# A change to a kernel

A Trainium2 kernel in Tile. Each change is traced through the code before it is run; then its result is given, and at the end why.

## The inputs

From the reference program:

~~~python
D_MODEL = 1024
BATCH = 1
SEQ = 1024
DEPTH = 2
DEC_BATCH = 8
DEC_SEQ = 4
PAST_LEN = 4096
PAGE_SIZE = 128
HEAD_DIM = 128
N_DIL_HEADS = 4
DIL_GROUPS = ((128, 1), (512, 4), (2048, 16))
N_GROUPS = len(DIL_GROUPS)
DIL_SPAN = 128
ATT_WIDTH = N_DIL_HEADS * HEAD_DIM
N_CROSS_HEADS = 4
CROSS_WIDTH = N_CROSS_HEADS * HEAD_DIM
N_MEM = 256
ROT_DIM = HEAD_DIM // 4
ROPE_THETA = 500000.0
S5_WIDTH = ATT_WIDTH
S5_GROUP = 16
S5_GROUPS = S5_WIDTH // S5_GROUP
S5_STATE = 64
D_FF = 2816
CONV_W = 3
BLOCK = 128
EPS = 1e-6
NEG = -1e30
N_A_LAYERS = (DEPTH + 1) // 2
N_B_LAYERS = DEPTH // 2
QKV_WIDTH = 3 * N_GROUPS * ATT_WIDTH
IN_A = QKV_WIDTH + CROSS_WIDTH
IN_B = S5_WIDTH + CROSS_WIDTH
MIX_OUT = ATT_WIDTH + CROSS_WIDTH
SCALE = HEAD_DIM ** -0.5
kernel_name = 'dilated_s5_hybrid_decode_step'
~~~

The reference program's inputs, by name, type and shape:

~~~text
x_prompt: float32 [1, 1024, 1024]
x_sample: float32 [8, 4, 1024]
cache_win0_kv: float32 [1, 8, 128, 2, 4, 128]
cache_win1_kv: float32 [1, 8, 512, 2, 4, 128]
cache_win2_kv: float32 [1, 8, 2048, 2, 4, 128]
cache_mem_kv: float32 [2, 8, 256, 2, 4, 128]
state_s5: float32 [1, 8, 2, 32, 64]
state_ffn_conv: float32 [2, 8, 2, 5632]
mem_prompt: float32 [1, 256, 1024]
g_mix: float32 [2, 1024]
g_ffn: float32 [2, 1024]
w_in_a: float32 [1, 1024, 5120]
g_q_dil: float32 [1, 3, 128]
g_k_dil: float32 [1, 3, 128]
w_in_b: float32 [1, 1024, 1024]
s5_lam_re: float32 [1, 32, 64]
s5_lam_im: float32 [1, 32, 64]
s5_log_dt: float32 [1, 32]
s5_b_re: float32 [1, 32, 64, 16]
s5_b_im: float32 [1, 32, 64, 16]
s5_c_re: float32 [1, 32, 16, 64]
s5_c_im: float32 [1, 32, 16, 64]
s5_d: float32 [1, 32, 16]
w_glu: float32 [1, 512, 512]
b_glu: float32 [1, 512]
g_mem: float32 [2, 1024]
w_mem_kv: float32 [2, 1024, 1024]
g_q_cross: float32 [2, 128]
g_k_cross: float32 [2, 128]
w_out: float32 [2, 1024, 1024]
w_up: float32 [2, 1024, 5632]
conv_w: float32 [2, 3, 5632]
conv_b: float32 [2, 5632]
w_down: float32 [2, 2816, 1024]
~~~

## The kernel

This version passes the check below. Parts that the changes do not touch are left out, as marked.

~~~python
import math
from collections import deque
from contextlib import ExitStack
import numpy as np
import concourse.bass as bass
import concourse.tile as tile
from concourse import mybir
F32 = mybir.dt.float32
F32R = mybir.dt.float32r
I32 = mybir.dt.int32
AF = mybir.ActivationFunctionType
ALU = mybir.AluOpType
AX = mybir.AxisListType
P = 128
# ... lines 15 to 52 left out
    same = (i[:, None] // 64) == (i[None, :] // 64)
# ... lines 54 to 94 left out
        self.dma, self.written, self.used, self.rings, self.held = {}, {}, {}, {}, set()
# ... lines 96 to 146 left out
                cost = 0.107 if turn else max(n * 4 / 2400 + 0.008, 0.107) + 0.03 if wide else max(n / 2400, 0.025) + 0.0025
            elif eng == "scalar":
                vecs = sum(hasattr(kw.get(x), "tensor") for x in ("scale", "bias", "accum_out"))
                cost = (0.051 if src.space == bass.MemoryType.PSUM else 0.094) + n * 0.833e-3 + 0.0935 * vecs
            elif eng == "gpsimd":
                cost = 0.147 + n * 2.105e-3
            else:
                k = max(n, src.free_size()) if op.startswith("reduce") else n
                vecs = any(hasattr(kw.get(x), "tensor") for x in ("scalar", "scalar1", "scalar2"))
                fast = op == "tensor_scalar" and all(a.space != bass.MemoryType.PSUM for a in ins + outs)
                cost = 0.065 + 0.065 * vecs + k * 1.04e-3 * (6 if op == "reciprocal" else 0.5 if fast else 1)
            end = self.t[eng] = start + cost
        for o in outs:
            lo, hi = self.span(o)
            w = self.written.setdefault(o.tensor.name, [])
            w[:] = [x for x in w if not (lo <= x[0] and x[1] <= hi)] + [(lo, hi, end, eng if op != "dma_start" else "dma")]
        for a in ins + outs:
            self.used[a.tensor.name] = max(self.used.get(a.tensor.name, 0.0), end)
class MeterEngine:
    OPS = ("matmul", "transpose", "dma_start", "activation", "copy", "square", "memset", "tensor_copy", "tensor_tensor",
           "tensor_scalar", "scalar_tensor_tensor", "tensor_tensor_scan", "tensor_tensor_reduce", "reduce_max", "reduce_sum", "reciprocal")
    def __init__(self, meter, name, engine):
        self.meter, self.name, self.engine = meter, name, engine
    def __getattr__(self, op):
        f = getattr(self.engine, op)
        if op not in self.OPS:
            return f
        def call(*args, **kw):
            self.meter.note(self.name, op, args, kw)
            return f(*args, **kw)
        return call
class Lane:
    def __init__(self):
        self.q, self.gate = deque(), ()
    def append(self, g):
        self.q.append(g)
    def __len__(self):
        return len(self.q)
    def step(self):
        try:
            g = next(self.q[0])
            self.gate = g if isinstance(g, tuple) else () if g is None else (g,)
        except StopIteration:
            self.q.popleft()
            self.gate = ()
    def has(self, what):
        return bool(self.gate) and self.gate[0] is what
    def side(self):
        return self.has(DVE) or self.has(ACT)
DVE, ACT, WAIT = "vector", "scalar", "wait"
class Kernel:
    def __init__(self, ctx, tc, I, O, dbg=None):
        self.m = Meter(tc.nc)
        self.tc, self.nc, self.I, self.O = tc, self.m, I, O
        self.cp = ctx.enter_context(tc.tile_pool(name="cp", bufs=1))
        self.sb = ctx.enter_context(tc.tile_pool(name="sb", bufs=1))
        self.dr = ctx.enter_context(tc.tile_pool(name="dr", bufs=1, space=bass.MemoryType.DRAM))
        self.psd = ctx.enter_context(tc.tile_pool(name="psd", bufs=PD, space=bass.MemoryType.PSUM))
        self.psm = ctx.enter_context(tc.tile_pool(name="psm", bufs=PM, space=bass.MemoryType.PSUM))
        self.uid = 0
        self.lanes = [Lane() for _ in range(14)]
        self.bulk = deque()
        self.bulk_at, self.bulk_on = 80.0, True
        self.xsp = [None] * 8
        self.wplan, self.wraw, self.wsp = [], {}, {}
        self.wi, self.wdeep, self.wlate = 0, 2, {}
        self.idle = False
    def _t(self, tag, shape, dt, bufs):
        self.uid += 1
        return self.sb.tile(list(shape), dt, tag=tag, name=f"{tag}{self.uid}", bufs=bufs)
    def A(self, shape=(P, 4, NT), dt=F32R):
        return self._t("A", shape, dt, 4)
# ... lines 219 to 231 stand in the diff
            t = self.psd.tile(list(shape), F32, tag="d", name=f"pd{self.uid}")
            self.m.bank("d", PD, t, hold)
        else:
            t = self.psm.tile(list(shape), F32, tag="m", name=f"pm{self.uid}")
            self.m.bank("m", PM, t, hold)
        return t
    def pd(self):
        while self.m.taken("d"):
            self.pump(True)
        self.uid += 1
        t = self.psd.tile([P, 512], F32, tag="d", name=f"pd{self.uid}")
        self.m.bank("d", PD, t)
        return t
    def c(self, name, lo=0, hi=None):
        o, w = COFF[name]
        return self.const[:, o + lo:o + (w if hi is None else hi)]
    def gate(self, lane):
        if lane.has(WAIT):
            return math.inf
        if lane.side():
            first = self.m.t[lane.gate[0]]
        else:
            first = self.m.bank_free("m", PM) if self.m.taken("m") < PM - 1 else math.inf
            if self.idle and self.m.taken("d") < PD - 1:
                first = min(first, self.m.bank_free("d", PD))
        return max(first, self.due(lane))
    def due(self, lane):
        return self.m.ready(lane.gate[lane.side():], lane.gate[0] if lane.side() else "tensor") if not lane.has(WAIT) else math.inf
    def pump(self, force=False):
        now, moved = self.m.t["tensor"] + 0.1, False
        self.wtick(now)
        for lane in sorted((x for x in self.lanes if len(x)), key=lambda x: (x is self.lanes[2], self.due(x))):
            if len(lane) and lane.has(WAIT):
                lane.step()
                moved |= not lane.has(WAIT)
            for _ in range(4):
                if not len(lane) or self.gate(lane) > now + 0.6 * (lane is self.lanes[2]):
                    break
                side = lane.side()
                lane.step()
                moved = True
                if not side:
                    break
        if force and not moved:
            lanes = [x for x in self.lanes if len(x)]
            if lanes:
                min(lanes, key=lambda x: (self.gate(x), x in self.lanes[0:3:2], self.due(x))).step()
        if self.bulk and self.bulk_on and now > self.bulk_at:
            self.bulk_at = now + 24.0
            o, i = self.bulk.popleft()
            self.nc.sync.dma_start(out=o, in_=i)
    def rest(self, n):
        for _ in range(n):
            yield
    def drain(self, *which):
        self.until(lambda: not any(len(self.lanes[i]) for i in (which or range(len(self.lanes)))))
    def until(self, done):
        self.idle = True
        while not done():
            self.pump(True)
        self.idle = False
    def wload(self, i):
        if i >= len(self.wplan) or i in self.wraw or i in self.wsp:
            return
        aps = self.wplan[i]
        if not isinstance(aps, list):
            aps = [aps]
        raw, k = self.B((P, sum(a.shape[1] for a in aps)) + tuple(aps[0].shape[2:])) if len(aps[0].shape) > 2 else self.B(aps[0].shape), 0
        for a in aps:
            self.nc.sync.dma_start(out=raw[:, k:k + a.shape[1]], in_=a)
            k += a.shape[1]
        self.wraw[i] = raw
    def whigh(self, i):
        raw = self.wraw.pop(i)
        hi, lo = self.B(raw.shape, F32R), self.B(raw.shape, F32R)
# ... lines 307 to 309 left out
    def wlow(self, i, eng=None):
        hi, lo = self.wsp[i]
        (eng or self.nc.vector).tensor_tensor(out=lo, in0=self.wlate.pop(i), in1=hi.bitcast(F32), op=ALU.subtract)
# ... lines 313 to 338 left out
        mm(ps, wh, ah, start=start, stop=False)
        mm(ps, wh, al, start=False, stop=False)
        mm(ps, wl, ah, start=False, stop=stop)
    def dense(self, kt, wat, aat, cgs=CG, along=False):
        if along:
            ps = [self.pd() for _ in cgs]
# ... lines 345 to 360 left out
        ps = self.dense(kt, lambda k: (hi[:, k, :], lo[:, k, :]), aat, cgs, along)
        self.pump()
        return ps
    def rstd_small(self, ssq, shape, inv_n, n=P):
        nc = self.nc
        v, t = (self.T(shape)[:n] for _ in range(2))
        b = self.T(shape, I32)[:n]
        r = self.T(shape)[:n]
        stt = nc.vector.scalar_tensor_tensor
# ... lines 370 to 372 left out
        for _ in range(3):
            nc.vector.tensor_tensor(out=t, in0=y, in1=y, op=ALU.mult)
            stt(out=t, in0=t, scalar=-0.5, in1=v, op0=ALU.mult, op1=ALU.mult)
            stt(out=r, in0=t, scalar=1.5, in1=y, op0=ALU.add, op1=ALU.mult)
# ... lines 377 to 380 left out
    def rowcast(self, ap1d, n=P):
        return ap1d.unsqueeze(0).to_broadcast([n, ap1d.shape[0]])
    def setup(self):
        nc, I = self.nc, self.I
# ... lines 385 to 389 left out
        nc, I = self.nc, self.I
# ... lines 391 to 396 left out
        ps = self.pm()
# ... lines 398 to 414 left out
    def mem_load(self):
        mt = [self.B((P, D)) for _ in range(2)]
# ... lines 417 to 419 left out
    def mem_prep(self, l, mt):
# ... lines 421 to 424 left out
        else:
            b = [self.B((P, 4, 256), F32R) for _ in range(4)]
            hl = self.memhl = lambda j, k: b[j * 2 + k // 4][:, k % 4, :]
        for k in range(8):
# ... lines 429 to 434 left out
            nc.vector.scalar_tensor_tensor(out=hl(1, k), in0=ps, scalar=self.g_mem(l, k), in1=hl(0, k).bitcast(F32), op0=ALU.mult, op1=ALU.subtract)
    def mem_norm(self, mt):
        nc = self.nc
        ss = self.T((P, 2))
# ... lines 439 to 446 left out
    def mem_kv(self, l):
        nc = self.nc
        hl = self.memhl
        kv = [self.B((P, D)) for _ in range(2)]
        kmt = self.B((P, 4, 256))
        out = self.O["p_mem"][l, 0].rearrange("m s h d -> m s (h d)")
        for hf in range(2):
            ps = [self.pd() for _ in range(2)]
# ... lines 455 to 472 left out
    def mem_keys(self, l, kv, kmt, out):
# ... lines 474 to 476 left out
        gk, ss = self.M(), self.T((P, 2, 4))
        nc.gpsimd.dma_start(out=gk, in_=self.rowcast(self.I["g_k_cross"][l]))
        for r in range(2):
            yield DVE, kv[r][:, :512]
            junk = self.M()
# ... lines 482 to 505 left out
    def start(self):
        nc, I = self.nc, self.I
# ... lines 508 to 517 left out
        self.xa = [self.L((P, 4, NT)) for _ in range(2)]
        self.x = [self.xa[k // 4][:, k % 4, :] for k in range(8)]
        self.xss = self.T((P, 9))
        nc.vector.memset(self.xss, 1.0)
        self.xsd, self.xsds = self.B(), 0
        for _ in gains:
# ... lines 524 to 545 left out
    def x_turn(self):
        nc = self.nc
        for _ in range(2):
# ... lines 549 to 580 left out
    def x_norm(self):
        nc = self.nc
        for g in range(3):
# ... lines 584 to 588 left out
            for j in range(3):
                dgs.append(self.M())
                nc.vector.tensor_scalar(out=dgs[j], in0=self.ident, scalar1=rs[:, j:j + 1], scalar2=None, op0=ALU.mult)
            yield tuple(dgs)
# ... lines 593 to 599 left out
    def x_scale(self):
        nc = self.nc
        hi, lo = self.h0
        for j in range(2):
            hi[j], lo[j] = self.A(), self.A()
            for g, (c0, n) in enumerate(CG):
# ... lines 606 to 608 left out
                for k in range(5):
# ... lines 610 to 616 left out
                    if prev is not None:
                        (nc.gpsimd if k < 4 else nc.vector).tensor_tensor(out=prev[0], in0=prev[1], in1=prev[2].bitcast(F32), op=ALU.subtract)
# ... lines 619 to 627 left out
    def split_to(self, src, hi, lo):
        self.nc.scalar.copy(out=hi, in_=src)
        self.nc.vector.tensor_tensor(out=lo, in0=src, in1=hi.bitcast(F32), op=ALU.subtract)
    def norm_dense(self, g, cgs, evac):
# ... lines 632 to 634 left out
        rs = self.T((P, 9))
# ... lines 636 to 640 left out
        def diag(i):
            for x, c, n in tokens(i):
                dgs[x] = self.M()
# ... lines 644 to 649 left out
        def scale(i):
            c0, n = CG[i]
            prev = None
            for k in range(9):
# ... lines 654 to 660 left out
                if prev is not None:
                    (nc.vector if k % 4 == 3 else nc.gpsimd).tensor_tensor(out=prev[0], in0=prev[1], in1=prev[2].bitcast(F32), op=ALU.subtract)
# ... lines 663 to 695 left out
        ws = [self.wnext(False, nc.gpsimd) for _ in range(2)]
        self.wdeep = 0
        for i in range(3):
# ... lines 699 to 706 left out
            ps = [self.pd() for _ in range(2)]
# ... lines 708 to 719 left out
    def spill_x(self, k):
        self.xsp[k] = self.dr.tile([P, NT], F32, name=f"xsp{self.uid}_{k}")
# ... lines 722 to 726 left out
    def residual(self, m, ps, last, spill=False):
# ... lines 728 to 748 left out
    def cross_evac(self, l, h, ps, q, qs, sqs):
        nc = self.nc
        sq = [self.S((P, 256)) for _ in range(4)]
# ... lines 752 to 763 left out
    def cross_scale(self, sq, a, done):
        nc = self.nc
        yield tuple(sq)
        ps = self.pm((P, 8, 64))
# ... lines 768 to 773 left out
    def cross_p(self, h, b0, q, a, done, kmt, kv, dst):
# ... lines 775 to 779 left out
        for st in range(b0, b0 + 5):
# ... lines 781 to 786 left out
            if st < b0 + 4:
                yield DVE, ps[:, :256]
                mx, nb, sm, rc = (self.T((P, 1)) for _ in range(4))
# ... lines 790 to 792 left out
            if st < b0 + 4:
                w = self.S((P, 256))
# ... lines 795 to 798 left out
            if st < b0 + 4:
# ... lines 800 to 807 left out
                t = self.S((P, 2, P))
# ... lines 809 to 813 left out
    def cross_s(self, l, qs, sqs, dst, ring_of, lane=None):
        nc = self.nc
        ps = self.pm((P, 8, 64))
# ... lines 817 to 819 left out
        a = self.T((P, 1))
        nc.vector.tensor_scalar(out=a, in0=rs, scalar1=SCALE, scalar2=None, op0=ALU.mult)
        yield ACT, a
        ssum, o = self.T((P, 8)), self.M()
# ... lines 824 to 830 left out
        def half(e):
            for s in range(2):
                fetch(e, s)
            for b in range(e, NB, ways):
# ... lines 835 to 852 left out
                mx, nb = self.T((P, 1)), self.T((P, 1))
# ... lines 854 to 857 left out
                w = self.S((P, 256))
# ... lines 859 to 865 left out
                t = self.S((P, 2, P))
# ... lines 867 to 887 left out
        st, rc = self.T((P, 1)), self.T((P, 1))
# ... lines 889 to 894 left out
        o2 = self.M()
# ... lines 896 to 902 left out
    def rope(self, x, nb, n, cos, sin):
        nc = self.nc
        xv = x[:, :, 0:32].rearrange("p b (h f) -> p b h f", h=2)
        t1, t2 = self.S((P, nb, 2, 16))[:n], self.S((P, nb, 2, 16))[:n]
        cb = cos.unsqueeze(2).to_broadcast([n, nb, 2, 16])
# ... lines 908 to 910 left out
        nc.vector.tensor_tensor(out=xv[:, :, 0, :], in0=t1[:, :, 0, :], in1=t2[:, :, 0, :], op=ALU.subtract)
        nc.vector.tensor_tensor(out=xv[:, :, 1, :], in0=t1[:, :, 1, :], in1=t2[:, :, 1, :], op=ALU.add)
    def group_consts(self):
        nc, I = self.nc, self.I
# ... lines 915 to 931 left out
    def attn(self, g, h, f, rt, gb):
# ... lines 933 to 939 left out
        def normed(ts, gain):
            ss = self.T((P, 2, 8))
            for s, t in enumerate(ts):
                for hf in range(2):
                    yield t[:, hf * 4:hf * 4 + 4, :]
                    for i in range(hf * 4, hf * 4 + 4):
                        nc.scalar.activation(out=self.M(), in_=t[:, i, :], func=AF.Square, accum_out=ss[:, s, i:i + 1])
# ... lines 947 to 984 left out
    def scores(self, g, h, part, qT, kT, vt):
# ... lines 986 to 990 left out
        for j in (part, part + 2):
            blocks = [(e, 2 * j + e, 0 if two(2 * j + e) else P) for e in range(2)]
            s, o = self.pm((P, 2, 256), True), self.S((P, 2, 130))
# ... lines 994 to 997 left out
            nb, w = self.T((P, 2)), [self.S((P, 256)) for _ in range(2)]
# ... lines 999 to 1006 left out
            yield tuple(w)
            p2, t = self.pm((P, 2, 2, P), True), [self.S((P, 2, P)) for _ in range(2)]
# ... lines 1009 to 1016 left out
            yield tuple(t)
# ... lines 1018 to 1061 left out
    def split(self, src, hi, lo):
# ... lines 1063 to 1066 left out
        eng.tensor_tensor(out=lo, in0=src, in1=hi.bitcast(F32), op=ALU.subtract)
    def combine(self, row, x01, x2):
        nc = self.nc
        xs = (x01[:, 0], x01[:, 1], x2)
        mx, den, rc = self.T((P, 4)), self.T((P, 4)), self.T((P, 4))
        f, fs = self.T((P, 3, 4)), self.T((P, 3, 4))
        tt = nc.vector.tensor_tensor
        tt(out=mx, in0=xs[0][:, :, 128], in1=xs[1][:, :, 128], op=ALU.max)
        tt(out=mx, in0=mx, in1=xs[2][:, :, 128], op=ALU.max)
        for g in range(3):
            tt(out=f[:, g, :], in0=xs[g][:, :, 128], in1=mx, op=ALU.subtract)
# ... lines 1078 to 1082 left out
        tt(out=den, in0=fs[:, 0, :], in1=fs[:, 1, :], op=ALU.add)
        tt(out=den, in0=den, in1=fs[:, 2, :], op=ALU.add)
        nc.vector.reciprocal(out=rc, in_=den)
        tt(out=f, in0=f, in1=rc.unsqueeze(1).to_broadcast([P, 3, 4]), op=ALU.mult)
        yield DVE
        for g in range(3):
            x = xs[g][:, :, 0:P]
            nc.gpsimd.tensor_tensor(out=x, in0=x, in1=f[:, g, :].unsqueeze(2).to_broadcast([P, 4, P]), op=ALU.mult)
# ... lines 1091 to 1095 left out
        ps = self.pm((P, 4, P), True)
# ... lines 1097 to 1101 left out
    def swa_init(self):
# ... lines 1103 to 1109 left out
        self.sw_m, self.sw_s = self.T((P, 16)), self.T((P, 16))
        self.nring, self.sw_ready, self.sw_done = 0, 0, 0
    def swa_prep(self, g, h, sm, gb):
        nc, I = self.nc, self.I
# ... lines 1114 to 1117 left out
        ps = self.pm((P, 4, P))
        st, sv = self.S((NSM, 2, P)), self.M((NSM, P))
# ... lines 1120 to 1123 left out
        ro = self.T((NSM, 2, 16))
        nc.gpsimd.dma_start(out=ro, in_=I["rope_s"].rearrange("p (a f) -> p a f", a=2))
        yield DVE, st, ro
        ss = self.T((P, 2))[:NSM]
        for s in range(2):
            self.sumsq(ss[:, s:s + 1], st[:, s, :], self.M()[:NSM])
# ... lines 1130 to 1133 left out
        self.rope(st, 2, NSM, ro[:, 0].unsqueeze(1).to_broadcast([NSM, 2, 16]), ro[:, 1].unsqueeze(1).to_broadcast([NSM, 2, 16]))
# ... lines 1135 to 1139 left out
        for s, t in enumerate(self.reps[self.sw_ready % 2]):
            nc.gpsimd.dma_start(out=t.rearrange("p a d -> p (a d)"),
                                in_=sc[s].rearrange("(b t) d -> b (t d)", t=4).unsqueeze(1).to_broadcast([NB, 16, 512]))
# ... lines 1143 to 1145 left out
    def swa(self, g, h):
        nc, I = self.nc, self.I
# ... lines 1148 to 1171 left out
        mk, sco = self.T((P, 48)), self.T((P, 12, 4))
# ... lines 1173 to 1189 left out
        for idx, (s, ci) in enumerate(order):
# ... lines 1191 to 1194 left out
            if s == 1 and ci == 0:
                sf = sco[:, :J]
                nc.vector.tensor_tensor(out=sf, in0=sf, in1=mk[:, :J * 4].rearrange("p (j t) -> p j t", t=4), op=ALU.add)
                mg, sg = self.T((P, 4)), self.T((P, 4))
                mo, so = self.sw_m[:, x0:x1], self.sw_s[:, x0:x1]
                nc.vector.reduce_max(out=mg, in_=sf.rearrange("p j t -> p t j"), axis=AX.X)
                if g > 0:
                    al = self.T((P, 4))
                    nc.vector.tensor_tensor(out=mg, in0=mo, in1=mg, op=ALU.max)
                    nc.vector.tensor_tensor(out=al, in0=mo, in1=mg, op=ALU.subtract)
                    nc.scalar.activation(out=al, in_=al, func=AF.Exp, scale=SCALE)
                nc.vector.tensor_copy(out=mo, in_=mg)
                nc.vector.tensor_tensor(out=sf, in0=sf, in1=mg.unsqueeze(1).to_broadcast([P, J, 4]), op=ALU.subtract)
# ... lines 1208 to 1215 left out
            for pi, (sl, j, t, new) in enumerate(pairs(ci)):
                x = ((ks, vs)[s] if new else cur)[:, sl, :]
                if s == 0:
                    nc.vector.tensor_tensor_reduce(out=self.M(), in0=x, in1=q[:, t, :], scale=1.0, scalar=0.0,
# ... lines 1220 to 1227 left out
    def swa_final(self, j, dst):
# ... lines 1229 to 1232 left out
        ps = self.pm((P, 4, P))
        self.nc.tensor.transpose(ps[:8, 0, :], self.sw_m[:, j * 8:j * 8 + 8], self.ident)
        self.nc.tensor.transpose(ps[:8, 1, :], self.sw_s[:, j * 8:j * 8 + 8], self.ident)
        mt, stt = self.M((8, P)), self.M((8, P))
        nc.scalar.copy(out=mt, in_=ps[:8, 0, :])
        nc.scalar.copy(out=stt, in_=ps[:8, 1, :])
        yield DVE, mt, stt
        mx, den, rc = (self.T((8, 8)) for _ in range(3))
        mv = mt.rearrange("x (b q) -> x b q", q=16)
        sv = stt.rearrange("x (b q) -> x b q", q=16)
        nc.vector.reduce_max(out=mx, in_=mv, axis=AX.X)
        nc.vector.tensor_tensor(out=mv, in0=mv, in1=mx.unsqueeze(2).to_broadcast([8, 8, 16]), op=ALU.subtract)
        yield ACT, mt
        nc.scalar.activation(out=mt, in_=mt, func=AF.Exp, scale=SCALE)
        yield DVE, mt
        nc.vector.tensor_tensor(out=sv, in0=mv, in1=sv, op=ALU.mult)
        nc.vector.reduce_sum(out=den, in_=sv, axis=AX.X)
        nc.vector.reciprocal(out=rc, in_=den)
        nc.vector.tensor_tensor(out=mv, in0=mv, in1=rc.unsqueeze(2).to_broadcast([8, 8, 16]), op=ALU.mult)
        yield mt
        ps = self.pm()
        self.nc.tensor.transpose(ps[:, :8], mt, self.ident[:8, :8])
        wn = self.T((P, 8))
        nc.vector.tensor_copy(out=wn, in_=ps[:, :8])
        yield DVE, wn
        for x in range(8):
            nc.vector.tensor_scalar(out=ov[:, x, :], in0=ov[:, x, :], scalar1=wn[:, x:x + 1], scalar2=None, op0=ALU.mult)
        yield ov
        ps = self.pm((P, 8, 64))
        for x in range(8):
            nc.tensor.matmul(ps[:, x, :], ov[:, x, :], self.c("bones"), start=True, stop=True)
        for a in range(2):
            hs, ls = (dst[:, e, a, NPR:].rearrange("p (b t) -> p t b", t=4) for e in range(2))
            src = ps[:, a * 4:a * 4 + 4, 0:8]
            nc.scalar.copy(out=hs, in_=src)
            nc.vector.tensor_tensor(out=ls, in0=src, in1=hs.bitcast(F32), op=ALU.subtract)
        if j:
            self.ov = self.ring = self.reps = self.sw_m = self.sw_s = None
        self.sw_split = j + 1
    def exp_exact(self, out, x, z):
        nc = self.nc
        ts, stt = nc.vector.tensor_scalar, nc.vector.scalar_tensor_tensor
        xc, n, r, p = z(), z(), z(), z()
        ts(out=xc, in0=x, scalar1=-87.0, scalar2=88.0, op0=ALU.max, op1=ALU.min)
        ts(out=n, in0=xc, scalar1=1.0 / math.log(2.0), scalar2=12582912.0, op0=ALU.mult, op1=ALU.add)
        ts(out=n, in0=n, scalar1=-12582912.0, scalar2=None, op0=ALU.add)
        stt(out=r, in0=n, scalar=-0.693359375, in1=xc, op0=ALU.mult, op1=ALU.add)
        stt(out=r, in0=n, scalar=2.12194440e-4, in1=r, op0=ALU.mult, op1=ALU.add)
        ts(out=p, in0=r, scalar1=1.0 / 40320, scalar2=None, op0=ALU.mult)
        for f in (5040, 720, 120, 24, 6, 2, 1):
            stt(out=p, in0=p, scalar=1.0 / f, in1=r, op0=ALU.add, op1=ALU.mult)
        b = self.T((P, 16), I32)
        ts(out=b, in0=n, scalar1=127.0, scalar2=8388608.0, op0=ALU.add, op1=ALU.mult)
        stt(out=out, in0=p, scalar=1.0, in1=b.bitcast(F32), op0=ALU.add, op1=ALU.mult)
    def sin_of(self, out, th, turn, z):
        nc = self.nc
        ts, stt = nc.vector.tensor_scalar, nc.vector.scalar_tensor_tensor
        n, m, r = z(), z(), z()
        ts(out=n, in0=th, scalar1=1.0 / (2 * math.pi), scalar2=turn, op0=ALU.mult, op1=ALU.add)
        ts(out=n, in0=n, scalar1=12582912.0, scalar2=None, op0=ALU.add)
        ts(out=n, in0=n, scalar1=-12582912.0, scalar2=None, op0=ALU.add)
        c1, c2 = 6.28125, 0.0019350051879882812
        c3 = 2 * math.pi - c1 - c2
        stt(out=r, in0=n, scalar=-c1, in1=th, op0=ALU.mult, op1=ALU.add)
        stt(out=r, in0=n, scalar=-c2, in1=r, op0=ALU.mult, op1=ALU.add)
        stt(out=r, in0=n, scalar=-c3, in1=r, op0=ALU.mult, op1=ALU.add)
        ts(out=r, in0=r, scalar1=2 * math.pi * turn, scalar2=None, op0=ALU.add)
        ts(out=r, in0=r, scalar1=-3.1415925, scalar2=3.1415925, op0=ALU.max, op1=ALU.min)
        nc.scalar.activation(out=out, in_=r, func=AF.Sin)
    def s5_phases(self, mag, co, si):
        nc = self.nc
        tt = nc.vector.tensor_tensor
# ... lines 1305 to 1311 stand in the diff
            tt(out=u, in0=r, in1=r, op=ALU.mult)
            tt(out=v, in0=i, in1=i, op=ALU.mult)
            tt(out=u, in0=u, in1=v, op=ALU.add)
            nc.vector.tensor_scalar(out=u, in0=u, scalar1=-0.5, scalar2=1.5, op0=ALU.mult, op1=ALU.add)
            tt(out=r, in0=r, in1=u, op=ALU.mult)
            tt(out=i, in0=i, in1=u, op=ALU.mult)
        def times(ro, io, r, i, r1, i1, n):
            r1, i1 = (t.unsqueeze(2).to_broadcast([P, 16, n]) for t in (r1, i1))
            u, v = s1[:, :, :n], s2[:, :, :n]
            tt(out=u, in0=r, in1=r1, op=ALU.mult)
            tt(out=v, in0=i, in1=i1, op=ALU.mult)
            tt(out=u, in0=u, in1=v, op=ALU.subtract)
            tt(out=v, in0=r, in1=i1, op=ALU.mult)
            tt(out=f[:, :, :n], in0=i, in1=r1, op=ALU.mult)
            tt(out=io, in0=v, in1=f[:, :, :n], op=ALU.add)
            nc.vector.tensor_copy(out=ro, in_=u)
            unit(ro, io, n)
        br, bi = b
        for w, r in ((co, br), (si, bi)):
            nc.vector.tensor_copy(out=r[:, :, 1], in_=w)
        x = br[:, :, 1:2], bi[:, :, 1:2]
        unit(*x, 1)
# ... lines 1334 to 1340 stand in the diff
                nc.vector.tensor_copy(out=r[:, :, 1], in_=br[:, :, 16])
                nc.vector.tensor_copy(out=i[:, :, 1], in_=bi[:, :, 16])
            n = 1
            while n < top:
                times(r[:, :, n + 1:2 * n + 1], i[:, :, n + 1:2 * n + 1], r[:, :, 1:n + 1], i[:, :, 1:n + 1], r[:, :, n], i[:, :, n], n)
                n *= 2
# ... lines 1347 to 1353 stand in the diff
            tt(out=o[:, 1], in0=ar, in1=xi, op=ALU.mult)
            tt(out=t[:, 1], in0=ai, in1=xr, op=ALU.mult)
            yield DVE
            tt(out=o[:, 0], in0=o[:, 0], in1=t[:, 0], op=ALU.subtract)
            tt(out=o[:, 1], in0=o[:, 1], in1=t[:, 1], op=ALU.add)
            nc.sync.dma_start(out=self.d_rot[:, i], in_=o.rearrange("p r a b -> p r (a b)"))
            yield DVE
    def s5_prep(self):
        nc, I = self.nc, self.I
        tt, ts, stt = nc.vector.tensor_tensor, nc.vector.tensor_scalar, nc.vector.scalar_tensor_tensor
        self.d_win = self.dr.tile([P, 16, 2, P], F32, name="d_win")
        self.d_rot = self.dr.tile([P, 16, 2, P], F32, name="d_rot")
        self.d_cl = self.dr.tile([P, 16, 2, P], F32, name="d_cl")
        self.d_t = self.dr.tile([P, 32, P], F32, name="d_t")
        d_ks = self.dr.tile([16, 32, P], F32, name="d_ks")
        zt = [self.S((P, 16, 16)) for _ in range(2)]
        zi = [0]
        def z():
            zi[0] += 1
            return zt[(zi[0] - 1) // 16][:, (zi[0] - 1) % 16, :]
        rows = self.S((16, 2, P))
        nc.gpsimd.dma_start(out=rows[:, 0, :], in_=I["s5_lam_re"][0].rearrange("(i e) p -> i (e p)", e=2))
        nc.gpsimd.dma_start(out=rows[:, 1, :], in_=I["s5_lam_im"][0].rearrange("(i e) p -> i (e p)", e=2))
        ldt, drow, ldr = self.T((16, 2)), self.T((32, 16)), self.M((16, P))
        nc.gpsimd.dma_start(out=ldt, in_=I["s5_log_dt"][0].rearrange("(i e) -> i e", e=2))
        nc.gpsimd.dma_start(out=drow, in_=I["s5_d"][0])
        bre, bim = self.S((P, 16, 16)), self.S((P, 16, 16))
        nc.gpsimd.dma_start(out=bre, in_=I["s5_b_re"][0].rearrange("(i e) p c -> (e p) i c", e=2))
        nc.gpsimd.dma_start(out=bim, in_=I["s5_b_im"][0].rearrange("(i e) p c -> (e p) i c", e=2))
        cn = [self.S((P, 2, P)) for _ in range(2)]
        for ri, nm in enumerate(("s5_c_re", "s5_c_im")):
            v = I[nm][0].rearrange("(f i e) c p -> f e i c p", f=2, e=2)
            for f in range(2):
                for e in range(2):
                    nc.gpsimd.dma_start(out=cn[ri][:, f, e * 64:(e + 1) * 64], in_=v[f, e])
        zero = self.M()
        nc.gpsimd.memset(zero, 0.0)
        nc.gpsimd.dma_start(out=self.d_t, in_=zero.unsqueeze(1).to_broadcast([P, 32, P]))
        yield DVE, ldt
        nc.vector.tensor_copy(out=ldr.rearrange("i (e p) -> i e p", e=2), in_=ldt.unsqueeze(2).to_broadcast([16, 2, 64]))
        yield (rows, ldr, drow, *cn)
        ps = self.pm()
        for j in range(3):
            self.nc.tensor.transpose(ps[:, j * 16:(j + 1) * 16], rows[:, j, :] if j < 2 else ldr, self.ident[:16, :16])
        self.nc.tensor.transpose(ps[:16, 64:96], drow, self.ident[:32, :32])
        dT = self.T((16, 32))
        nc.vector.tensor_copy(out=dT, in_=ps[:16, 64:96])
        ar, ai, ld = z(), z(), z()
        for j, t in enumerate((ar, ai, ld)):
            nc.vector.tensor_copy(out=t, in_=ps[:, j * 16:(j + 1) * 16])
# ... lines 1404 to 1410 stand in the diff
        dt, xr, th, mag, co, si = (z() for _ in range(6))
        self.exp_exact(dt, ld, z)
        yield DVE
        tt(out=xr, in0=ar, in1=dt, op=ALU.mult)
        tt(out=th, in0=ai, in1=dt, op=ALU.mult)
        self.exp_exact(mag, xr, z)
        yield DVE
        self.sin_of(si, th, 0.0, z)
        self.sin_of(co, th, 0.25, z)
        yield DVE, co
        yield from self.s5_phases(mag, co, si)
        pwr, pwi = self.S((P, 16, 9)), self.S((P, 16, 9))
        nc.vector.memset(pwr[:, :, 0], 1.0)
        nc.vector.memset(pwi[:, :, 0], 0.0)
        lr, li = pwr[:, :, 1], pwi[:, :, 1]
        tt(out=lr, in0=mag, in1=co, op=ALU.mult)
        tt(out=li, in0=mag, in1=si, op=ALU.mult)
        t1, t2, den, fr, fi, x1 = (z() for _ in range(6))
        tt(out=t1, in0=ar, in1=ar, op=ALU.mult)
        tt(out=t2, in0=ai, in1=ai, op=ALU.mult)
        tt(out=den, in0=t1, in1=t2, op=ALU.add)
        nc.vector.reciprocal(out=den, in_=den)
        ts(out=x1, in0=lr, scalar1=-1.0, scalar2=None, op0=ALU.add)
        tt(out=t1, in0=x1, in1=ar, op=ALU.mult)
        tt(out=t2, in0=li, in1=ai, op=ALU.mult)
        tt(out=t1, in0=t1, in1=t2, op=ALU.add)
        tt(out=fr, in0=t1, in1=den, op=ALU.mult)
        tt(out=t1, in0=li, in1=ar, op=ALU.mult)
        tt(out=t2, in0=x1, in1=ai, op=ALU.mult)
        tt(out=t1, in0=t1, in1=t2, op=ALU.subtract)
        tt(out=fi, in0=t1, in1=den, op=ALU.mult)
        yield DVE
        a, b = z(), z()
        for k in range(2, 9):
            h = k // 2
            g = k - h
            tt(out=a, in0=pwr[:, :, h], in1=pwr[:, :, g], op=ALU.mult)
            tt(out=b, in0=pwi[:, :, h], in1=pwi[:, :, g], op=ALU.mult)
            tt(out=pwr[:, :, k], in0=a, in1=b, op=ALU.subtract)
            tt(out=a, in0=pwr[:, :, h], in1=pwi[:, :, g], op=ALU.mult)
            tt(out=b, in0=pwi[:, :, h], in1=pwr[:, :, g], op=ALU.mult)
            tt(out=pwi[:, :, k], in0=a, in1=b, op=ALU.add)
            yield DVE
        lm = self.lmat
        nc.vector.tensor_copy(out=lm[:, 0, 0, :], in_=pwr[:, :, 4])
# ... lines 1456 to 1462 stand in the diff
        tt(out=bbr, in0=bbr, in1=t3, op=ALU.subtract)
        tt(out=bbi, in0=bim, in1=frb, op=ALU.mult)
        tt(out=t3, in0=bre, in1=fib, op=ALU.mult)
        tt(out=bbi, in0=bbi, in1=t3, op=ALU.add)
        yield DVE
        dd = [self.S((16, 16, 16)) for _ in range(2)]
        for hf in range(2):
            tt(out=dd[hf], in0=self.ident[:16, :16].unsqueeze(1).to_broadcast([16, 16, 16]),
               in1=dT[:, hf * 16:(hf + 1) * 16].unsqueeze(2).to_broadcast([16, 16, 16]), op=ALU.mult)
        prv = [self.S((P, 16, 8)) for _ in range(2)]
        for tau in range(8):
            nc.vector.tensor_copy(out=prv[0][:, :, tau], in_=pwr[:, :, 7 - tau])
            nc.vector.tensor_copy(out=prv[1][:, :, tau], in_=pwi[:, :, 7 - tau])
        yield DVE
        for q in range(8):
            cl = []
# ... lines 1479 to 1503 stand in the diff
                tt(out=ks[:, :, 0:16], in0=ks[:, :, 0:16], in1=dv, op=ALU.add)
                nc.gpsimd.dma_start(out=d_ks.rearrange("c (i e) x -> c e i x", e=2)[:, e, q * 2:q * 2 + 2, :], in_=ks)
                yield
        for q in range(8):
            nc.gpsimd.dma_start(out=self.d_t[q * 16:(q + 1) * 16, :, q * 16:], in_=d_ks[:, :, 0:P - q * 16])
        yield
        for i in range(16):
            yield DVE
            br_, bi_ = (c[:, i].unsqueeze(1).to_broadcast([P, 8, 16]) for c in (bbr, bbi))
            pr_, pi_ = (c[:, i].unsqueeze(2).to_broadcast([P, 8, 16]) for c in prv)
            t, o = self.S((P, 8, 16)), self.S((P, 2, 8, 16))
            tt(out=o[:, 0], in0=br_, in1=pr_, op=ALU.mult)
            tt(out=t, in0=bi_, in1=pi_, op=ALU.mult)
            tt(out=o[:, 0], in0=o[:, 0], in1=t, op=ALU.subtract)
            yield DVE
            tt(out=t, in0=br_, in1=pi_, op=ALU.mult)
            tt(out=o[:, 1], in0=bi_, in1=pr_, op=ALU.mult)
            tt(out=o[:, 1], in0=o[:, 1], in1=t, op=ALU.add)
            yield o
            ps = self.pm((P, 4, P))
            for ri in range(2):
                self.nc.tensor.transpose(ps[:, ri, :], o[:, ri].rearrange("p t c -> p (t c)"), self.ident)
            w = self.S((P, 2, P))
            nc.scalar.copy(out=w, in_=ps[:, 0:2, :])
            nc.gpsimd.dma_start(out=self.d_win[:, i], in_=w)
            yield
    def s5_init(self):
        nc, I = self.nc, self.I
        self.s5u, self.s5b = self.L((P, 32, 144)), self.L((P, 2, 16, 145))
        self.s5r = self.S((P, 2, 16, 8))
        bt = self.s5b
        nc.gpsimd.memset(bt[:, :, :, 8:17], 0.0)
        for hf in range(2):
            r = self.B((16, D))
            nc.sync.dma_start(out=r, in_=I["state_s5"][0].rearrange("b r g p -> (b r) (g p)")[:, hf * D:(hf + 1) * D])
            yield r
            ps = self.pm((P, 32, 16))
            for i in range(8):
                self.nc.tensor.transpose(ps[:, i, :], r[:, i * P:(i + 1) * P], self.ident[:16, :16])
            nc.vector.tensor_copy(out=bt[:, :, hf * 8:hf * 8 + 8, 0:8], in_=ps[:, 0:8, :].rearrange("p i (b r) -> p r i b", r=2))
    def s5_u_evac(self, m, i, ps):
        nc = self.nc
        if i == 0:
            self.up[m] = self.B((P, 8, P)), self.M((P, 8, 16))
            nc.gpsimd.memset(self.up[m][1], 0.0)
        up, us = self.up[m]
        c0, n = CG[i]
        n = min(n, NPR - c0)
        src = ps[:, :n].rearrange("p (c t) -> p c t", t=8)
        dst = up[:, :, c0 // 8:(c0 + n) // 8].rearrange("p t c -> p c t")
        if i == 1:
            nc.vector.tensor_copy(out=dst, in_=src)
        else:
            nc.scalar.copy(out=dst, in_=src)
        if i < 2:
            return
        self.up[m] = None
        src = ps[:, 320:352].rearrange("p (b t) -> p b t", t=4)
        nc.vector.tensor_copy(out=us[:, 0:4, 0:8].rearrange("p t b -> p b t"), in_=src)
        nc.vector.tensor_copy(out=us[:, 4:8, 8:16].rearrange("p t b -> p b t"), in_=src)
        nc.sync.dma_start(out=self.d_u[m * P:(m + 1) * P, :, 16:144], in_=up)
        nc.sync.dma_start(out=self.d_u[m * P:(m + 1) * P, :, 0:16], in_=us)
        uv = self.d_u.rearrange("(g c) t x -> t c g x", c=16)
        win, rot = self.B((P, 4, 2, P)), self.B((P, 4, 2, P))
        nc.sync.dma_start(out=win, in_=self.d_win[:, m * 4:m * 4 + 4])
        nc.sync.dma_start(out=rot, in_=self.d_rot[:, m * 4:m * 4 + 4])
        for tau in range(8):
            nc.sync.dma_start(out=self.s5u[tau * 16:(tau + 1) * 16, m * 8:m * 8 + 8], in_=uv[tau][:, m * 8:m * 8 + 8])
        self.lanes[0].append(self.s5_states(m, win, rot))
    def s5_states(self, m, win, rot):
        nc = self.nc
        tt = nc.vector.tensor_tensor
        u, bt = self.s5u, self.s5b
        i0, i1 = m * 4, m * 4 + 4
        tl, cl = self.B((P, 8, P)), self.B((P, 4, 2, P))
        nc.sync.dma_start(out=tl, in_=self.d_t[:, m * 8:m * 8 + 8])
        nc.sync.dma_start(out=cl, in_=self.d_cl[:, i0:i1])
        yield u[:, m * 8:m * 8 + 8], win
        for i in range(i0, i1):
            ps = self.pm((P, 2, 256))
            for e in range(2):
                for ri in range(2):
                    nc.tensor.matmul(ps[e * 64:(e + 1) * 64, ri, :136], win[:, i - i0, ri, e * 64:(e + 1) * 64], u[:, 2 * i + e, 8:144], start=True, stop=True)
# ... lines 1587 to 1591 left out
        wr, wi = (rot[:, :, j, :].unsqueeze(1).to_broadcast([P, 2, 4, P]) for j in range(2))
        t = self.B((P, 2, 4, P))
        for back in range(2):
# ... lines 1595 to 1598 left out
            tt(out=x[:, 0], in0=x[:, 0], in1=t[:, 1], op=ALU.subtract if back else ALU.add)
            tt(out=x[:, 1], in0=x[:, 1], in1=t[:, 0], op=ALU.add if back else ALU.subtract)
            yield DVE
            if not back:
                for ri in range(2):
                    for i in range(i0, i1):
                        y = bt[:, ri, i, 17:145]
                        nc.vector.tensor_tensor_scan(out=y, data0=self.rho[:, i:i + 1].to_broadcast([P, P]), data1=y, initial=0.0, op0=ALU.mult, op1=ALU.add)
        del t, rot, x, wr, wi
        self.lanes[2].append(self.s5_out(m, tl, cl))
    def s5_out(self, m, tl, cl):
# ... lines 1610 to 1612 left out
        yield bt[:, 1, m * 4:m * 4 + 4, 17:145], tl, cl
        ye = y.rearrange("p (i e) x -> p e i x", e=2)
        for j in range(0, 4, 2):
            ps = [self.pm((P, 2, 256)) for _ in range(2)]
            for w in range(2):
                for e in range(2):
                    nc.tensor.matmul(ps[e][:, w, :144], tl[:, (j + w) * 2 + e, :], ye[:, e, j + w, :], start=True, stop=False)
                for ri in range(2):
                    for e in range(2):
                        sl = slice(e * 64, e * 64 + 64)
                        nc.tensor.matmul(ps[e][:, w, :144], cl[sl, j + w, ri, :], bt[sl, ri, m * 4 + j + w, 0:144], start=False, stop=ri == 1)
# ... lines 1624 to 1631 left out
    def s5_final(self):
        nc = self.nc
        tt = nc.vector.tensor_tensor
# ... lines 1635 to 1637 left out
        sf = self.S((P, 16, 8, 2))
        sfv = sf.rearrange("p i b r -> p r i b")
        for o in range(2):
            yield DVE
            t = self.S((P, 2, 16, 8))
            tt(out=t, in0=bt[:, :, :, 0:8], in1=self.lmat[:, o].unsqueeze(3).to_broadcast([P, 2, 16, 8]), op=ALU.mult)
            tt(out=sfv[:, o], in0=t[:, 0], in1=t[:, 1], op=ALU.add)
            tt(out=sfv[:, o], in0=sfv[:, o], in1=sr[:, o], op=ALU.add)
        fin = self.T((P, 32))
# ... lines 1647 to 1650 left out
        ps = self.pm((P, 4, P))
        self.nc.tensor.transpose(ps[:32, 0, :], fin, self.ident)
        po = self.M((32, P))
# ... lines 1654 to 1678 left out
    def glu(self):
# ... lines 1680 to 1683 left out
        for m in range(4):
# ... lines 1685 to 1690 left out
            for lo, hi, t in ((0, NPR, 8), (NPR, NT, 4)):
# ... lines 1692 to 1695 left out
                nc.vector.scalar_tensor_tensor(out=ls, in0=src, scalar=0.5, in1=hs.bitcast(F32), op0=ALU.mult, op1=ALU.subtract)
# ... lines 1697 to 1725 left out
    def conv(self, ct, i, ps, out):
        nc = self.nc
        w = [self.cw[:, j, ct:ct + 1] for j in range(4)]
        stt = nc.vector.scalar_tensor_tensor
        ident = AF.Identity
        if i == 0:
            nc.scalar.activation(out=out[:, 0:352], in_=ps[:, 0:352], func=ident, scale=w[2], bias=w[3])
            stt(out=out[:, 1:352], in0=ps[:, 0:351], scalar=w[1], in1=out[:, 1:352], op0=ALU.mult, op1=ALU.add)
            stt(out=out[:, 2:352], in0=ps[:, 0:350], scalar=w[0], in1=out[:, 2:352], op0=ALU.mult, op1=ALU.add)
# ... lines 1735 to 1738 left out
        stt(out=o, in0=ps[:, 1:1 + n], scalar=w[1], in1=o, op0=ALU.mult, op1=ALU.add)
        stt(out=o, in0=ps[:, 0:n], scalar=w[0], in1=o, op0=ALU.mult, op1=ALU.add)
        if i == 1:
            return
        ext = self.T((P, 8, 6))
# ... lines 1744 to 1751 left out
        stt(out=o, in0=ext[:, :, 1:5], scalar=w[1], in1=o, op0=ALU.mult, op1=ALU.add)
        stt(out=o, in0=ext[:, :, 0:4], scalar=w[0], in1=o, op0=ALU.mult, op1=ALU.add)
    def conv_load(self, l):
        nc, I = self.nc, self.I
        rows = [self.S((44, 2, P)) for _ in range(2)]
# ... lines 1757 to 1759 left out
        self.cw, self.cst = self.S((P, 4, 44)), self.B((P, 44, 18))
# ... lines 1761 to 1767 left out
        yield tuple(rows)
        ps = self.pm()
# ... lines 1770 to 1801 left out
    def gated(self, a, b, hi, lo):
# ... lines 1803 to 1809 left out
        nc.vector.tensor_tensor(out=lo, in0=a, in1=hi.bitcast(F32), op=ALU.subtract)
    def ffn(self, l, *side):
# ... lines 1812 to 1820 left out
        def down(c, late=iter(())):
            ws = [self.wnext(False) for _ in range(2)]
# ... lines 1823 to 1835 left out
        for c in range(NHT // 2):
            hid[c] = self.L((P, 2, 2, NT), F32R)
            for j in range(2):
# ... lines 1839 to 1849 left out
                if c == 0 or j == 0:
                    for _ in late:
# ... lines 1852 to 1873 left out
        I, W = self.I, self.wplan
# ... lines 1875 to 1916 left out
        I, O = self.I, self.O
# ... lines 1918 to 1924 left out
    def run(self):
# ... lines 1926 to 1931 left out
        self.og = [[self.dr.tile([NPR, 130], F32, name=f"og{g}_{h}") for h in range(4)] for g in range(3)]
        self.xm = [self.dr.tile([P, NPR], F32, name=f"xm{h}") for h in range(4)]
        self.scr = [[self.dr.tile([3, NSM, P], F32, name=f"scr{g}_{h}") for h in range(4)] for g in range(3)]
        xo = [[self.dr.tile([P, NT], F32, name=f"xo{l}_{h}") for h in range(4)] for l in range(2)]
# ... lines 1936 to 1946 left out
        qs, sqs = self.M((P, 4, NSM)), self.M((P, 4, NSM))
        self.scored, self.crossed, self.mix, self.mixed, self.sw_split, self.gathered = [0] * 4, 0, [], 0, 0, 0
        for n in range(12):
            hd, g = n // 3, n % 3
            self.until(lambda: all(len(x) <= n for x, n in zip(self.lanes, (1, 2, 3, 1))))
            for x in CROSS_AT.get(n, ()):
                ps = self.dense_w(8, h)
                q, a, done = self.B((P, NPR)), self.T((P, 8)), []
# ... lines 1955 to 1959 left out
            if n == 2:
                del kmt, kv
                self.lanes[9].append(self.combine_head(0))
                self.lanes[4].append(self.cross_s(0, qs, sqs, xo[0], lambda: [[self.B((P, 2, 512)) for _ in range(2)]]))
# ... lines 1964 to 1971 left out
            f, sm = [], self.M((P, 3, NSM))
# ... lines 1973 to 2021 left out
        qs, sqs = self.M((P, 4, NSM)), self.M((P, 4, NSM))
        cq = []
        for hd in range(4):
# ... lines 2025 to 2028 left out
            q, a, done = self.B((P, NPR)), self.T((P, 8)), []
# ... lines 2030 to 2062 left out
def kernel(**inputs):
# ... lines 2064 to 2069 left out
    for name, a in src.items():
        arrays[f"in_{name}"] = a
        ins[name] = nc.dram_tensor(f"in_{name}", a.shape, mybir.dt.from_np(a.dtype), kind="ExternalInput").ap()
    for name, shape in _OUTS:
        outs[name] = nc.dram_tensor(f"out_{name}", shape, F32, kind="ExternalOutput").ap()
# ... lines 2075 to 2077 left out
    return tuple(r.results[0][f"out_{n}"] for n, _ in _OUTS)
~~~

## The check

Each version is built for the chip and then run in the instruction-level simulator with its race detector on. The run must end, and the outputs must be finite and agree with the reference within bounds. A version can fail by a data race, a semaphore race, a deadlock, NaN or inf, wrong values, a read of memory that it has not written, or a refusal by the build. The simulator fills memory that was never written with NaN and refuses most reads of bytes that still belong to an earlier tile. Tile gives a tile its slot at its first write; tiles of one tag take their slots in the order in which the code first writes them, while other ready work may be reordered; a deadlock over slots is found when the kernel is built.

## Change 1, to the kernel above

~~~diff
--- before.py
+++ after.py
@@ -219,13 +219,13 @@
     def L(self, shape, dt=F32):
         return self._t("L", shape, dt, 2)
     def B(self, shape=(P, NT), dt=F32):
-        return self._t("B", shape, dt, 19)
-    def S(self, shape=(P, 288), dt=F32):
-        return self._t("S", shape, dt, 15)
+        return self._t("B", shape, dt, 20)
+    def S(self, shape=(P, 256), dt=F32):
+        return self._t("S", shape, dt, 14)
     def M(self, shape=(P, 128), dt=F32):
-        return self._t("M", shape, dt, 5)
+        return self._t("M", shape, dt, 4)
     def T(self, shape, dt=F32):
-        return self._t("T", shape, dt, 18)
+        return self._t("T", shape, dt, 15)
     def pm(self, shape=(P, 512), hold=False):
         self.uid += 1
         if self.idle and self.m.bank_free("d", PD) < self.m.bank_free("m", PM):
@@ -1305,7 +1305,7 @@
         nc.vector.tensor_copy(out=self.rho, in_=mag)
         for _ in range(3):
             tt(out=self.rho, in0=self.rho, in1=self.rho, op=ALU.mult)
-        a, b = self.S((P, 16, 2, 9)), [self.S((P, 16, 17)) for _ in range(2)]
+        a, b = ([self.S((P, 16, n)) for _ in range(2)] for n in (9, 17))
         f, s1, s2 = self.S((P, 16, 8)), self.S((P, 16, 8)), self.S((P, 16, 8))
         def unit(r, i, n):
             u, v = f[:, :, :n], s1[:, :, :n]
@@ -1334,7 +1334,7 @@
         for _ in range(3):
             times(*x, *x, br[:, :, 1], bi[:, :, 1], 1)
             yield DVE
-        for r, i, top in ((br, bi, 16), (a[:, :, 0, :], a[:, :, 1, :], 8)):
+        for r, i, top in ((br, bi, 16), (*a, 8)):
             nc.vector.memset(r[:, :, 0], 1.0)
             nc.vector.memset(i[:, :, 0], 0.0)
             if top == 8:
@@ -1347,7 +1347,7 @@
                 yield DVE
         for i in range(16):
             o, t = self.S((P, 2, 8, 16)), self.S((P, 2, 8, 16))
-            ar, ai = (a[:, i, j, 0:8].unsqueeze(2).to_broadcast([P, 8, 16]) for j in range(2))
+            ar, ai = (a[j][:, i, 0:8].unsqueeze(2).to_broadcast([P, 8, 16]) for j in range(2))
             xr, xi = (b[j][:, i, 0:16].unsqueeze(1).to_broadcast([P, 8, 16]) for j in range(2))
             tt(out=o[:, 0], in0=ar, in1=xr, op=ALU.mult)
             tt(out=t[:, 0], in0=ai, in1=xi, op=ALU.mult)
@@ -1404,7 +1404,8 @@
         pc = self.pm((P, 4, P))
         for j in range(4):
             self.nc.tensor.transpose(pc[:, j, :], cn[j // 2][:, j % 2, :], self.ident)
-        cre, cim = self.S((P, 16, 16)), self.S((P, 16, 16))
+        bc = self.B((P, 4, 16, 16))
+        cre, cim, bbr, bbi = (bc[:, j] for j in range(4))
         nc.scalar.copy(out=cre.rearrange("p i c -> p (i c)"), in_=pc[:, 0:2, :].rearrange("p a b -> p (a b)"))
         nc.scalar.copy(out=cim.rearrange("p i c -> p (i c)"), in_=pc[:, 2:4, :].rearrange("p a b -> p (a b)"))
         yield
@@ -1456,7 +1457,7 @@
         nc.vector.tensor_copy(out=lm[:, 1, 1, :], in_=pwr[:, :, 4])
         nc.vector.tensor_copy(out=lm[:, 1, 0, :], in_=pwi[:, :, 4])
         ts(out=lm[:, 0, 1, :], in0=pwi[:, :, 4], scalar1=-1.0, scalar2=None, op0=ALU.mult)
-        bbr, bbi, t3 = (self.S((P, 16, 16)) for _ in range(3))
+        t3 = self.S((P, 16, 16))
         frb, fib = (f.unsqueeze(2).to_broadcast([P, 16, 16]) for f in (fr, fi))
         tt(out=bbr, in0=bre, in1=frb, op=ALU.mult)
         tt(out=t3, in0=bim, in1=fib, op=ALU.mult)
@@ -1479,25 +1480,26 @@
             for i in (2 * q, 2 * q + 1):
                 cr_, ci_ = (c[:, i].unsqueeze(1).to_broadcast([P, 9, 16]) for c in (cre, cim))
                 pr_, pi_ = (c[:, i].unsqueeze(2).to_broadcast([P, 9, 16]) for c in (pwr, pwi))
-                t, o = self.S((P, 9, 16)), self.S((P, 2, 9, 16))
-                tt(out=o[:, 0], in0=cr_, in1=pr_, op=ALU.mult)
+                t, o = self.S((P, 9, 16)), [self.S((P, 9, 16)) for _ in range(2)]
+                tt(out=o[0], in0=cr_, in1=pr_, op=ALU.mult)
                 tt(out=t, in0=ci_, in1=pi_, op=ALU.mult)
-                tt(out=o[:, 0], in0=o[:, 0], in1=t, op=ALU.subtract)
+                tt(out=o[0], in0=o[0], in1=t, op=ALU.subtract)
                 yield DVE
                 tt(out=t, in0=cr_, in1=pi_, op=ALU.mult)
-                tt(out=o[:, 1], in0=ci_, in1=pr_, op=ALU.mult)
-                stt(out=o[:, 1], in0=o[:, 1], scalar=-1.0, in1=t, op0=ALU.mult, op1=ALU.subtract)
-                nc.gpsimd.dma_start(out=self.d_cl[:, i], in_=o.rearrange("p r k c -> p r (k c)")[:, :, 16:])
+                tt(out=o[1], in0=ci_, in1=pr_, op=ALU.mult)
+                stt(out=o[1], in0=o[1], scalar=-1.0, in1=t, op0=ALU.mult, op1=ALU.subtract)
+                for ri in range(2):
+                    nc.gpsimd.dma_start(out=self.d_cl[:, i, ri], in_=o[ri][:, 1:, :].rearrange("p k c -> p (k c)"))
                 cl.append(o)
                 yield DVE
-            yield tuple(cl)
+            yield tuple(t for o in cl for t in o)
             for e in range(2):
                 ps = self.pm((P, 4, P))
                 sl = slice(e * 64, e * 64 + 64)
                 for w in range(2):
                     i = q * 2 + w
                     for ri, bb in enumerate((bbr, bbi)):
-                        nc.tensor.matmul(ps[:16, w, :], bb[sl, i, :], cl[w][sl, ri, 0:8, :], start=ri == 0, stop=ri == 1)
+                        nc.tensor.matmul(ps[:16, w, :], bb[sl, i, :], cl[w][ri][sl, 0:8, :], start=ri == 0, stop=ri == 1)
                 ks = self.S((16, 2, P))
                 nc.scalar.copy(out=ks, in_=ps[:16, 0:2, :])
                 dv = dd[q // 4].rearrange("c (i e) x -> c e i x", e=2)[:, e, (q % 4) * 2:(q % 4) * 2 + 2, :]
~~~

### Trace

1. The diff, in order.
- Pools: tag B goes from 19 to 20 slots, S from 15 to 14 with default shape (P, 256), M from 5 to 4, T from 18 to 15.
- `s5_phases`: `a` changes from one S tile (P,16,2,9) to two S tiles (P,16,9).
- The loop tuple takes `*a`.
- `ar, ai` index `a[j][:, i, 0:8]`.
- `s5_prep`: `cre, cim, bbr, bbi` become views of one B tile `bc` (P,4,16,16).
- `t3` alone stays an S tile.
- The q loop: `o` becomes two S tiles (P,9,16), the `d_cl` store becomes two DMAs, the yield is flattened, and the matmul reads `cl[w][ri][sl, 0:8, :]`.

2. Space per partition. A tag is sized to its largest tile. NT follows from `ps[:, 320:352]` and three column groups: 1024 + 32 = 1056, so a B slot is 4224 bytes, and one more slot adds 4224.
- Old S maximum: (16,2,9) and (2,9,16) are 288 floats, 1152 bytes, and 15 slots make 17280.
- New S maximum: `self.S((P, 16, 17))` is still there at 272 floats, 1088 bytes, and 14 slots make 15232, a saving of 2048.
- M saves 512.
- The largest printed T tile is `self.T((P, 48))`, 192 bytes, and three slots save 576.
- Net growth: 4224 − 3136 = 1088 bytes.

The `cp` pool and other shapes are left out, so the total cannot be formed. The three cuts appear sized to pay for the B slot.

3. Is `a` written before it is read? For `top == 8`, `memset(r[:, :, 0], 1.0)` fills column 0 and `tensor_copy(out=r[:, :, 1], in_=br[:, :, 16])` fills column 1. Then `times` runs n=1 (column 2), n=2 (columns 3:5) and n=4 (columns 5:9). Columns 0 to 8 of both 9-wide tiles are written. `a[j][:, i, 0:8]` names the same values as the old `a[:, i, j, 0:8]`, for i=0 through 15.

4. `bc` is 1024 floats, 4096 bytes, within a B slot. Planes 0 and 1 are written whole by the two `nc.scalar.copy` lines. Planes 2 and 3 are first touched as outputs, in `tt(out=bbr, in0=bre, ...)` and `tt(out=bbi, in0=bim, ...)`, before they are read. Each plane is contiguous, so `rearrange("p i c -> p (i c)")` holds. The copies read PSUM on ScalarE, which is legal. `bc` lives to the last trip i=15, and the added B slot covers it.

5. The `d_cl` store. Old source: elements 16 to 143 of the flattened (k c), which is k=1..8. New source: `o[ri][:, 1:, :]`, also k=1..8, 128 contiguous floats into `d_cl[:, i, ri]`. The two DMAs write disjoint DRAM ranges. Both are issued from GpSimd after the DVE writes, and Tile tracks that dependency. The matmul at q=0, e=1 reads partitions 64:128 of both `bb` and `cl[w][ri]`, 128 columns, into `ps[:16, w, :]`. Flags and shapes are unchanged.

6. S slots at the start of `s5_prep`. A tile takes its slot at its first write and frees it after its last access. The first writes are `rows`, `bre`, `bim`, `cn[0]`, `cn[1]`, then `zt[0]`. `rows` and `cn` end at their transposes. z() calls: 3 + 6 + 4 + 4 = 17, so `zt[1]` is first written in the second `exp_exact`. With 3 + 3 + 6 + 2 more the total is 31, within 32 columns.

7. S slots in `s5_phases`. Long-lived: `zt[0]`, `zt[1]`, `bre`, `bim` (4).
- Old: also `cre`, `cim` (6), then `a`, `b`×2, `f`, `s1`, `s2` (12) during `times`. The rotation loop holds 6 + 3 + `o`, `t` = 11 of 15.
- New: 4 + `a`×2 + `b`×2 + 3 = 11 during `times`. The rotation loop holds 4 + 4 + 2 = 10 of 14.

The margin for other lanes stays 3 at the peak and 4 in the loop.

8. S slots at the `bbr` lines. Old: `zt[1]` (with `fr`, `fi`), `bre`, `bim`, `cre`, `cim`, `pwr`, `pwi`, `bbr`, `bbi`, `t3` = 10 of 15. New: `zt[1]`, `bre`, `bim`, `pwr`, `pwi`, `t3` = 6 of 14.

9. S slots in the q loop. Does splitting `o` exhaust the tag?
- Old base: `cre`, `cim`, `pwr`, `pwi`, `bbr`, `bbi`, `dd`×2, `prv`×2 = 10, plus `t`, two `o` and `ks` = 14 of 15.
- New base: `pwr`, `pwi`, `dd`×2, `prv`×2 = 6, plus four `o`, `t` and `ks` = 12 of 14.

At q=0, `t` of i=0 ends at its `stt`, so i=1 holds 6 + 4 + 1 = 11. At q=4 `dd[0]` is free. At q=7 the `o` tiles end at the e=1 matmuls. The worst margin of this routine rises from 1 to 2.

10. S users elsewhere now have 14 slots. `scores` holds `o`, two `w` and two `t` per lane. `cross_evac` holds four `sq`, and `conv_load` holds two `rows` and `cw`. How many lanes overlap is decided by lane assignments that are left out. The default shape changes from 288 to 256, and no printed call uses `self.S()` without a shape.

11. M with 4 slots. Does a long-lived set block a needed write? In the attention loop `qs` and `sqs` live from the `cross_evac` writes until `cross_s` reads them, and `o = self.M()` in `cross_s` lives to its end. `sm = self.M((P, 3, NSM))` lives until `swa_prep` consumes it. `swa_prep` takes `sv` and a scratch `self.M()[:NSM]`, and `normed` and `swa` take one scratch per instruction.
- If `qs`, `sqs`, `sm` and `sv` are all live when the `sumsq` scratch is needed, and none can end without it, the build deadlocks.
- `sm` is the input of `swa_prep` and `sv` sits beside `st`. The lines with their last reads are left out.
- `x_norm` holds three `dgs` of 4. `swa_final` holds `mt` and `stt`. `s5_prep` holds `ldr` and `zero` briefly.

No printed sequence needs a fifth slot.

12. T with 15 slots. Long-lived, among others: `sw_m`, `sw_s`, `xss`, `dT`, the `a` of each cross head, and `mk`, `sco`. Short-lived: `combine` takes five, `rstd_small` four, `cross_p` four. One lane stays below 15. Several lanes interleaved in program order could exceed it, and the interleaving comes from `pump`, whose driving lines are left out.

13. Ordering. All semaphores come from Tile, and a reused slot waits on the release of its earlier tile. Fewer slots therefore add waits rather than races. No wait that the data needs is removed by the diff, and no PSUM use changes.

14. Weighing. Values, indices and first writes in the rewritten S5 code close in steps 3 to 5, and its own slot margins hold or improve. Two faults stay possible, and no printed line makes either certain. The first is a slot deadlock at build from M at 4 or T at 15 under lane interleaving. The second is a refusal for about 1 KiB more SBUF. The riskiest new access is the read of `bbr`, `bbi` as planes of `bc`, closed by `tt(out=bbr, in0=bre, in1=frb, op=ALU.mult)` and its `bbi` twin. The printed lines point to a pass, with the slot deadlock a close second.

Verdict before the run: it passes the check (chance of passing: 50 in 100).

### Result

The version passed the check.

## Why change 1 passed

A near version deadlocked:

~~~text
DeadlockException: Deadlock detected!
Tile S2963_14527 (needed by I-14531, InstTensorTensor from kernel.py::176) is waiting for a slot of tag 'S' of pool 'sb' (bufs=14); all of that tag's slots are held by S2634_11872, S2773_12733, S2774_12734, S2906_14064, S2907_14065, S2936_14358, S2937_14359, S2947_14437, S2948_14438, S2949_14441, S2950_14442, S2956_14488, S2957_14489, S2964_14528.
If the tiles on a line above must be live at the same time, raise bufs= for their tag or give some of them another tag.
  line 2076, in kernel: with tile.TileContext(nc) as tc, ExitStack() as ctx, tc.manual_schedule():
~~~

From that version to this one:

~~~diff
--- before.py
+++ after.py
@@ -1405,5 +1405,6 @@
         for j in range(4):
             self.nc.tensor.transpose(pc[:, j, :], cn[j // 2][:, j % 2, :], self.ident)
-        cre, cim = self.S((P, 16, 16)), self.S((P, 16, 16))
+        bc = self.B((P, 4, 16, 16))
+        cre, cim, bbr, bbi = (bc[:, j] for j in range(4))
         nc.scalar.copy(out=cre.rearrange("p i c -> p (i c)"), in_=pc[:, 0:2, :].rearrange("p a b -> p (a b)"))
         nc.scalar.copy(out=cim.rearrange("p i c -> p (i c)"), in_=pc[:, 2:4, :].rearrange("p a b -> p (a b)"))
@@ -1457,5 +1458,5 @@
         nc.vector.tensor_copy(out=lm[:, 1, 0, :], in_=pwi[:, :, 4])
         ts(out=lm[:, 0, 1, :], in0=pwi[:, :, 4], scalar1=-1.0, scalar2=None, op0=ALU.mult)
-        bbr, bbi, t3 = (self.S((P, 16, 16)) for _ in range(3))
+        t3 = self.S((P, 16, 16))
         frb, fib = (f.unsqueeze(2).to_broadcast([P, 16, 16]) for f in (fr, fi))
         tt(out=bbr, in0=bre, in1=frb, op=ALU.mult)
~~~

The place that stops the near version is tag S in the q loop of `s5_prep`, cut to 14 slots while `o` becomes two tiles per i. A tile holds its slot from first write to last access, and the build reports a deadlock when every slot is held and no holder can end before the waiting write.

The matmuls on `cl[w][ri]` follow both trips of i, so four `o` tiles and `t` are live together.

In the near version `cre`, `cim`, `bbr`, `bbi`, `pwr`, `pwi`, `dd`×2 and `prv`×2 also sit in S: 10 + 5 = 15, above 14. The message lists five pairs (likely those ten), S2956 and S2957 (likely the first `o`), S2964 (likely the second `o[0]`) and S2634, not identified. S2963 is likely `t`, created before `o[0]` but written after it, at `tt(out=t, in0=ci_, in1=pi_, op=ALU.mult)`. That deadlock was found at build and gave no program.

`bc = self.B((P, 4, 16, 16))` moves four of the ten to tag B: 6 + 5 = 11 of 14, or 12 with one outside tile. The original kernel was protected by single `o` tiles and 15 slots: 10 + 3 = 13. The chip: not run.

The trace in hindsight. The forecast was right. Step 9 decided it: the base falls from 10 to 6 through `bc`.

Step 9 is false in "= 14 of 15", "= 12 of 14" and "rises from 1 to 2". `t` ends at its `stt`, before `ks` is written, so the peaks are 13 of 15 and 11 of 14, and the margin goes from 2 to 3.

Step 14 named the read of `bbr`, `bbi` as riskiest; the near run points to S slots.

Steps 2, 10, 11 and 12 rested on left-out lines. The result settles those doubts: the passing version has no slot deadlock on S, M or T, and no refusal for space.

To carry over. When a change cuts a tag's `bufs` and splits a tile into several, count the tiles of that tag that must be live together up to their last reader. Include long-lived tiles and those held by other lanes.
